# A change to a kernel

A Trainium2 kernel in raw Bass. Each change is traced through the code before it is run; then its result is given, and at the end why.

## The inputs

From the reference program:

~~~python
D_MODEL = 1024
BATCH = 1
SEQ = 256
DEPTH = 1
CHUNK = 64
N_MIXERS = 3
PLE_DIM = 256
D_FF = 4 * D_MODEL
NORM_EPS = 1e-6
SSM_GROUP = 16
SSM_GROUPS = D_MODEL // SSM_GROUP
SSM_STATE = 64
DT_MIN = 1e-3
DT_MAX = 1e-1
CONV_WIDTH = 3
FOX_HEAD_DIM = 64
FOX_HEADS = D_MODEL // FOX_HEAD_DIM
Q_BLOCK = 128
N_SSM_LAYERS = len(range(0, DEPTH, N_MIXERS))
N_CONV_LAYERS = len(range(1, DEPTH, N_MIXERS))
N_FOX_LAYERS = len(range(2, DEPTH, N_MIXERS))
DEPTH_2 = 2
GRID_W = 64
CTX_LEN = 256
HEAD_DIM = 64
BRANCH_WIDTH = D_MODEL // 2
FOURIER_GROUP_DIM = 64
FOURIER_GROUPS = BRANCH_WIDTH // FOURIER_GROUP_DIM
CONV_WIDTH_2 = BRANCH_WIDTH
CONV_KERNEL = 31
GQA_Q_HEADS = BRANCH_WIDTH // HEAD_DIM
GQA_GROUP = 4
GQA_KV_HEADS = GQA_Q_HEADS // GQA_GROUP
DIFF_QK_DIM = HEAD_DIM
DIFF_V_DIM = 2 * HEAD_DIM
DIFF_HEADS = BRANCH_WIDTH // DIFF_V_DIM
N_BRANCH = 4
FFN_HIDDEN = -(-8 * D_MODEL // (3 * 256)) * 256
ROPE_BASE = 10000.0
AXIS_ROT_DIM = HEAD_DIM // 2
EPS = 1e-6
def setup_inputs(seed=0):
    out = dict(first_inputs(seed))
    for name, value in second_inputs(seed + 1).items():
        if name != "x":
            out[name + "_2"] = value
    return out
def setup_inputs(seed=0):
    import zlib
    import numpy as np
    out = dict(_drawn_inputs(seed))
    spreads = {}
    factors = {'norm_ple': 8.0,
     'ssm_lam_re': 8.0,
     'ssm_lam_im': 2.874,
     'ssm_log_dt': 2.889,
     'ssm_b_re': 3.976,
     'ssm_b_im': 3.963,
     'ssm_c_re': 4.088,
     'ssm_c_im': 3.996,
     'norm_mix_2': 8.0,
     'conv_b_2': 8.0,
     'conv_ln_g_2': 8.0,
     'conv_ln_b_2': 8.0,
     'q_norm_2': 8.0,
     'k_norm_2': 8.0,
     'lam_q1_2': 4.267,
     'lam_k1_2': 3.067,
     'lam_q2_2': 3.862,
     'lam_k2_2': 5.504,
     'diff_norm_2': 8.0,
     'norm_ffn_2': 6.947,
     'final_norm_2': 2.908}
    for name, (base, spread) in spreads.items():
        noise = np.random.default_rng([zlib.crc32(name.encode()), seed]).standard_normal(out[name].shape)
        drawn = base * np.exp(spread * noise) if base else spread * noise
        out[name] = __import__('jax').numpy.asarray(drawn.astype(out[name].dtype))
    for name, factor in factors.items():
        out[name] = (out[name] * factor).astype(out[name].dtype)
    return out
~~~

## The kernel

This version passes the check below. Parts that the changes do not touch are left out, as marked.

~~~python
from contextlib import ExitStack
import numpy as np
import concourse.bass as bass
from concourse import mybir
F32 = mybir.dt.float32
F32R = mybir.dt.float32r
I32 = mybir.dt.int32
ALU = mybir.AluOpType
ACT = mybir.ActivationFunctionType
AX_X = mybir.AxisListType.X
P = 128
D = 1024
KD = D // P
SEQ = 256
CTX = 256
EPS = 1e-6
LN_EPS = 1e-5
FF1 = 4096
GROUPS, GH, STATE = 64, 16, 64
CH = 8
NCH = SEQ // CH
PAIRS = GROUPS // 2
# ... lines 23 to 31 left out
C_ID, C_DFT, C_DIM, C_ROPE, C_EYE, C_SEL, C_END = 0, 128, 640, 896, 1024, 1040, 1072
C_REP, C_CHK, C_ALL = 1072, 1200, 1216
REP, CHK = 128, 256
# ... lines 35 to 61 left out
        self.eng, self.sem, self.n = eng, sem, 0
    def add(self, ins):
        ins.then_inc(self.sem, 1)
        self.n += 1
        return ins
    def value(self):
        return self.n
    def wait(self):
        self.eng.wait_ge(self.sem, self.value())
# ... lines 71 to 75 left out
def build(nc, A, out, spill):
    ctx = ExitStack()
    with ctx:
# ... lines 79 to 91 left out
        def sem(name):
            return ctx.enter_context(nc.semaphore(name))
        const = sb("const", [P, C_END])
        ones = sb("ones", [P, P])
# ... lines 96 to 100 left out
        x, x_at, _ = at("x", [P, KD, SEQ + CTX])
# ... lines 102 to 109 left out
        ident = const[:, C_ID:C_ID + P]
        gb = ctx.enter_context(nc.psum_tensor("gb", [P, 4, 512], F32))
        mb = ctx.enter_context(nc.psum_tensor("mb", [P, 4, 512], F32))
        def area(start, limit):
            o = [start]
            def take(name, shape, dt=F32):
                t, _, e = at(name, shape, dt, offset=o[0])
# ... lines 117 to 122 left out
        xnat = part_a("xnat", [P, 2, D])
        vnat = at("vnat", [P, 4, P], F32, offset=arena0 + 32768)[0]
        cnat = part_a("cnat", [P, 2, 4, P])
        lnat = part_a("lnat", [PAIRS, 4, P])
        part_b = area(arena0, arena0 + 32768)
        F = part_b("F", [P, 2, 8, 2, CH, GH])
        V = part_b("V", [P, NCH, 2, PAIRS])
        w1 = part_b("w1", [P, 4, 2, P])
# ... lines 131 to 136 left out
        sq = part_c("sq", [P, D])
        tE = sq
        gnat = part_c("gnat", [GROUPS, GH])
        grep = part_c("grep", [GROUPS, CH, GH])
        ss = part_c("ss", [P, 4, 2])
        chk = part_c("chk", [P, 2, GH])
        fac = part_c("fac", [P, GROUPS + NCH])
        sine = part_c("sine", [P, 1])
        part_w = area(arena0 + 32768 + 16384, arena0 + 65536)
        Bb = part_w("Bb", [P, 2, PAIRS, GH])
# ... lines 147 to 150 left out
        E = part_d("E", [P, PAIRS, 2, CH, GH])
        toep_at = part_d.mark[0]
        toep = part_d("toep", [P, CH, GROUPS, GH])
        Fg = [F[:, 0], F[:, 1], F2, E[:, 24:32]]
        h32 = at("h32", [NCH, CH, D], F32, offset=arena1)[0]
# ... lines 156 to 158 left out
        S = part_d("S", [P, NCH, 2, PAIRS])
# ... lines 160 to 230 left out
        fhl = part_h("fhl", [P, FH, SEQ + CTX], F32R)
        s_const = sem("identity_loaded")
        s_small = sem("selectors_loaded")
        s_tab = sem("tables_loaded")
        s_pw = sem("powers_ready")
# ... lines 236 to 242 stand in the diff
        s_vt = sem("vectors_transposed")
        s_ct5 = sem("c_transposed")
        s_vc = sem("vectors_copied")
        s_Ctc = sem("c_copied")
        s_lc = sem("lambda_copied")
        s_th = sem("silu_tanh_ready")
        s_gr = sem("mixer_gain_spread")
        s_chk = sem("rstd_by_chunk_ready")
        s_fp5 = sem("factors_multiplied")
        s_fac = sem("factors_copied")
        s_F0 = sem("F_row_zero_copied")
        s_h32 = [sem(f"x_by_chunk_loaded{j}") for j in range(CH // 2)]
# ... lines 255 to 263 left out
        s_act = sem("act_step")
        s_dve = sem("dve_step")
        s_pool = sem("pool_step")
        s_ones = sem("ones_set")
        s_xt = sem("x_transposed")
# ... lines 269 to 277 left out
        s_ss = sem("squares_summed")
        s_U = sem("U_transposed")
# ... lines 280 to 313 left out
        s_x1 = sem("residual_added")
# ... lines 315 to 356 left out
        s_mx = sem("mixed_pair_complete")
        s_mh = sem("mixed_hi")
        s_ml = sem("mixed_lo")
        s_ft = sem("ffn_tanh")
# ... lines 361 to 367 stand in the diff
        s_Bb = sem("b_scaled")
        s_mod = sem("modulation_ready")
        s_res = sem("residual_complete")
        s_squ = sem("square_summed")
# ... lines 372 to 379 left out
        glu = A["ssm_w_glu"][0]
        m1, m2 = A["mlp_w1"][0], A["mlp_w2"][0]
        plw, plg = A["ple_w"][0], A["ple_gate_w"][0]
        wada = A["w_ada_2"]
# ... lines 384 to 387 left out
        p_glu = phase("glu", 8, 4, lambda it, j: cols(glu, it * 512 + (j // 2) * 256 + (0 if j % 2 else D)),
# ... lines 389 to 397 left out
        for l in range(LAYERS):
            win, wf = A["w_in_2"][l], [A[n][l] for n in ("w_four_2", "w_conv_2", "w_gqa_2", "w_diff_2")]
            f1, f3, f2, wo = A["w_ffn1_2"][l], A["w_ffn3_2"][l], A["w_ffn2_2"][l], A["w_out_2"][l]
# ... lines 401 to 404 left out
            def branch(b, l=l, win=win, wf=wf, q=q):
                q["b", b] = phase(f"branch{b}{l}", 8, 4,
                                  lambda it, j: cols(wf[b], it * 512 + (j // 2) * 256) if j % 2 else
                                  cols(win, it * 512 + (COL["gate"] + b * D + (j // 2) * 256)),
# ... lines 409 to 485 left out
        def load(sp, g):
            if g >= RING:
                last = RINGSEQ[g - RING]
                if last[0] == "ada":
                    sp.wait_ge(ada_used, last[1] + 1)
                else:
                    sp.wait_ge(w_ready, 2 * (last[1].m0 + last[2] + 1))
            now = RINGSEQ[g]
            if now[0] == "ada":
                l, b = divmod(now[1], ADA)
                sp.dma_start(rawv(g % RING, KD), cols(wada[l], b * 256)).then_inc(landed[g % RING], 16)
            else:
# ... lines 498 to 503 left out
                sp.dma_start(rawv(g % RING, p.kts[j], p.cols), p.src(it, j)).then_inc(landed[g % RING], 16)
        def toep_dma(sp):
            sp.wait_ge(s_T0, 1)
            sp.wait_ge(s_Kc, 2)
            for j in range(CH - 1):
                low = GH * (CH - 1 - j)
                sp.dma_start(toep[low:P, j, :, :], toep[0:P - low, CH - 1, :, :]).then_inc(s_T, 16)
# ... lines 511 to 519 left out
        ada_acc = [gb[:, 3, 0:256], mb[:, 2, 0:256], mb[:, 3, 0:256], mb[:, 2, 0:256]]
        ada_out = [gb[:, 3, 256:320], mb[:, 2, 256:320], mb[:, 3, 256:320], mb[:, 2, 320:384]]
        def ada_block(pe, n):
            i, (n0, n1) = next((i, g) for i, g in enumerate(GROUPS_ADA) if g[0] <= n < g[1])
# ... lines 524 to 532 left out
        def ada_copy(act, i):
            act.wait_ge(ada_used, GROUPS_ADA[i][1])
            act.wait_ge(s_at, i)
            nc.scalar.copy(adat[:, :], ada_acc[i]).then_inc(s_ac, 1)
        def ada_select(pe, i):
            pe.wait_ge(s_ac, i + 1)
            for b in range(2):
                ins = nc.tensor.matmul(ada_out[i][:, 32 * b:32 * b + 32], adat[:, b * P:b * P + P],
                                       const[:, C_SEL:C_END], start=True, stop=True)
# ... lines 542 to 544 left out
        def _(sp):
            sp.dma_start(const[:, 0:C_DFT], A["consts"][:, 0:C_DFT]).then_inc(s_const, 16)
            vec = [(0, "b_ada_2", 96), (96, "norm_mix", 8), (104, "norm_ffn", 8), (112, "norm_ple", 8),
                   (120, "norm_final", 8)]
            vec3 = [("norm_mix_2", 16), ("norm_ffn_2", 16), ("final_norm_2", 8), ("conv_b_2", 8),
                    ("conv_ln_g_2", 8), ("conv_ln_b_2", 8), ("c_2", 8), ("c_ctx_2", 8), ("diff_norm_2", 2)]
            def rows(name):
                a = A[name]
                if len(a.shape) == 2:
                    a = a.rearrange("l n -> (l n)")
# ... lines 555 to 560 stand in the diff
            nd = 0
            for r, n, k in vec:
                sp.dma_start(vnat[r:r + k, 0, :], rows(n)).then_inc(s_vnat, 16)
                nd += 1
            for l in range(LAYERS):
                sp.dma_start(vnat[0:TAPS * 4, 1 + l, :],
                             A["conv_w_2"][l].rearrange("k (t p) -> (k t) p", p=P)).then_inc(s_vnat, 16)
                nd += 1
            r = 0
            for n, k in vec3:
                sp.dma_start(vnat[r:r + k, 3, :], rows(n)).then_inc(s_vnat, 16)
# ... lines 572 to 574 left out
            for g in range(len(RINGSEQ)):
                if g == TABLES_AT:
                    sp.wait_ge(s_fp5, 1)
                    sp.dma_start(const[:, C_DFT:C_EYE], A["consts"][:, C_DFT:C_EYE]).then_inc(s_tab, 16)
                if g == TOEP_AT:
                    toep_dma(sp)
                for l in range(LAYERS):
                    here = x[:, :, 0:layer_T(l)]
                    if g == L2[l]["zf"].g[1]:
                        sp.wait_ge(s_xf, l + 1)
                        sp.dma_start(spill[:, :, 0:layer_T(l)], here).then_inc(s_xs, 16)
                    if g == L2[l]["b", 3].g[6]:
                        sp.wait_ge(s_xs, 16 * (l + 1))
                        sp.wait_ge(s_ott, l + 1)
                        sp.dma_start(here, spill[:, :, 0:layer_T(l)]).then_inc(s_xd, 16)
                load(sp, g)
            sp.wait_ge(s_out, 16 * 2)
        def unit_view(p, j, T):
            return gb[:, 2 * unit(p, j)[0], 0:T]
        def tview(p, j, nt):
            b = 2 * unit(p, j)[0]
            return gb[:, b:b + 2, :].rearrange("p b (t n) -> p (b t) n", n=256)[:, 0:nt, :]
# ... lines 597 to 612 left out
        def split_hi(act, g, h):
# ... lines 614 to 618 left out
            nc.scalar.copy(split_half(wh, p, j, h), raw_half(p, it, j, h)).then_inc(hi_ready, 1)
# ... lines 620 to 629 left out
        def gemm_act(act, p, evac, before=None, tail=None, split_first=True):
# ... lines 631 to 663 left out
        NORMS = [(1, SEQ, True), (1, SEQ, True)]
# ... lines 665 to 670 left out
        SIX = {n: i + 1 for i, n in enumerate((0, 1, 2, 4, 5, 7, 8))}
        LAST = {0: 1, 1: 2, 2: 3, 4: 4, 5: 6, 7: 7, 8: 9}
        def squares_act(act, n, ring):
            T = SEQ if n == 2 else NORMS[n][1]
            act.wait_ge(s_sp, SIX[n])
            if n in (5, 8):
                act.wait_ge(s_xr, LAST[n] - 1)
                nc.scalar.activation(ring[:, 0, 0:T], x[:, 6, 0:T], ACT.Square)
                act.wait_ge(s_xr, LAST[n])
                nc.scalar.activation(ring[:, 1, 0:T], x[:, 7, 0:T], ACT.Square).then_inc(s_sq, 1)
            else:
                act.wait_ge(s_xr, LAST[n])
                nc.scalar.activation(ring[:, 0:2, 0:T], x[:, 6:8, 0:T], ACT.Square).then_inc(s_sq, 1)
        def norm_act(act, n, src, ring, ready=None):
            kt, T, _ = NORMS[n]
            for k in range(kt):
# ... lines 687 to 689 left out
                nc.scalar.activation(ring[:, k % 4, 0:T], src(k), ACT.Square).then_inc(s_sq, 1)
        def first_norm_pe(pe, late):
            pe.wait_ge(s_sp, SIX[2])
            for t in range(2):
                ts = slice(t * P, t * P + P)
                for i in range(2):
                    nc.tensor.matmul(mb[:, t, 0:1], sqr[:, 2 + i, ts], ones[:, 0:1], start=(i == 0), stop=False)
                nc.tensor.matmul(mb[:, t, 1:2], wsq[:, ts], ones[:, 0:1], start=False, stop=False)
# ... lines 698 to 704 left out
            for t in range(2):
                for i in range(2):
                    nc.tensor.matmul(mb[:, t, 2:3], cxsq[:, 2 + i, t * P:t * P + P], ones[:, 0:1],
                                     start=(i == 0), stop=False)
                for i in range(4):
                    sq = (sqr[:, i, SEQ:SEQ + CTX] if i < 2 else cxsq2[:, i - 2, :])[:, t * P:t * P + P]
# ... lines 711 to 716 stand in the diff
            ins.then_inc(s_rb, 1)
            pe.wait_ge(s_dg1, 1)
# ... lines 719 to 728 stand in the diff
                pe.wait_ge(s_sp, SIX[n])
                for t in range(T // P):
                    for i in range(2):
                        nc.tensor.matmul(mb[:, t, 0:1], ring[:, 2 + i, t * P:t * P + P], ones[:, 0:1],
                                         start=(i == 0), stop=False)
                pe.wait_ge(s_sq, sq0[n] + 1)
                for t in range(T // P):
                    for i in range(2):
                        ins = nc.tensor.matmul(mb[:, t, 0:1], ring[:, i, t * P:t * P + P], ones[:, 0:1],
                                               start=False, stop=(i == 1))
                ins.then_inc(s_squ, 1)
            for k in range(kt if kt > 1 else 0):
                pe.wait_ge(s_sq, sq0[n] + k + 1)
                for t in range(T // P):
                    ins = nc.tensor.matmul(mb[:, t, 0:1], ring[:, k % 4, t * P:t * P + P], ones[:, 0:1],
                                           start=(k == 0), stop=(k == kt - 1))
                ins.then_inc(s_squ, 1)
        def norm_spread_pe(pe, n, dg):
            T = NORMS[n][1]
            pe.wait_ge(s_dg, n + 1)
            for t in range(T // P):
                ins = nc.tensor.matmul(mb[:, 0, t * P:t * P + P], dg[:, t, :], ident, start=True, stop=True)
            ins.then_inc(s_rb, 1)
        def rsqrt(T1, ms, y, t, ib, total, scale, eps, wide=None):
            def step(ins):
                T1.add(ins)
                T1.wait()
            v = nc.vector
            if total is not None:
                step(v.tensor_scalar(ms, total, scale, eps, ALU.mult, ALU.add))
            step(v.tensor_scalar(ib.bitcast(I32), ms.bitcast(I32), 1, None, ALU.arith_shift_right))
            step(v.tensor_scalar(y.bitcast(I32), ib.bitcast(I32), -1.0, 1597463007.0, ALU.mult, ALU.add))
            for i in range(3):
                step(v.tensor_tensor(t, y, y, ALU.mult))
                step(v.scalar_tensor_tensor(t, t, -0.5, ms, ALU.mult, ALU.mult))
                if i == 2 and wide is not None:
                    t, y = (a.unsqueeze(2).to_broadcast([P, a.shape[1], P]) for a in (t, y))
                    T1.add(v.scalar_tensor_tensor(wide, t, 1.5, y, ALU.add, ALU.mult))
                    return
                step(v.scalar_tensor_tensor(y, t, 1.5, y, ALU.add, ALU.mult))
# ... lines 769 to 788 left out
        def rms_head_dve(dve, T1, n, dg, count, eps):
            kt, T, _ = NORMS[n]
# ... lines 791 to 798 left out
            dve.sem_inc(s_dg, 1)
        def first_rms_dve(dve, T1):
# ... lines 801 to 818 left out
            dve.sem_inc(s_dg, 1)
            T1.add(v.tensor_tensor(dg1[:, 0:2, :], wide, y[:, :, 0:1].to_broadcast([P, 2, P]), ALU.mult))
            T1.wait()
            dve.sem_inc(s_dg1, 1)
# ... lines 823 to 833 left out
        def squares(T1, ring, f, nf, ts, more=None):
            if f >= 6:
                T1.wait()
                T1.eng.sem_inc(s_xr, 1)
# ... lines 838 to 855 left out
        def operand_act(act, n, ring, shift=None):
            _, T, _ = NORMS[n]
            for k in range(KD):
                act.wait_ge(s_xn, op0[n] - KD + k + 1)
                if shift is None:
                    nc.scalar.copy(xh[:, k, 0:T], ring[:, k % 4, 0:T]).then_inc(s_xh, 1)
# ... lines 862 to 866 left out
        def norm_dve(dve, T1, n, gain, ring, dg, in_place=False, shift=None):
            _, T, _ = NORMS[n]
# ... lines 869 to 901 left out
        ITEMS = []
# ... lines 903 to 942 left out
        def exponential(act, n, c):
# ... lines 944 to 946 left out
            nc.scalar.activation(probs[:, c % PROBS, 0:nk(n)], gb[:, c % 4, 0:nk(n)], ACT.Exp,
                                 bias=mx[:, 0, c % 8:c % 8 + 1], scale=1.0,
                                 accum_out=mx[:, 1, c % 8:c % 8 + 1]).then_inc(s_ex, 1)
# ... lines 950 to 973 left out
        def grouped_pe(pe, l):
# ... lines 975 to 989 left out
            for i in range(len(mine) + LAG + 1):
                if i < len(mine):
                    _, _, t, h, keys, c0 = ITEMS[mine[i][0]]
# ... lines 993 to 1005 left out
        def grouped_act(act, l):
            mine = pairs(l)
            def copies(n, e):
# ... lines 1009 to 1012 left out
                nc.scalar.copy(gprobt[:, (2 * g + e) % 4, 0:nk(n)], mb[:, n % 2, 0:nk(n)]).then_inc(s_tc, 1)
            for i in range(len(mine) + LAG + 1):
# ... lines 1015 to 1020 left out
                if i >= LAG + 1:
                    n0 = mine[i - LAG - 1][0]
                    _, _, t, h, _, _ = ITEMS[n0]
                    g = pair_index(n0)
                    act.wait_ge(s_go, g + 1)
                    nc.scalar.copy(brh[:, h // 2, t * P:t * P + P], mb[:, 2 + g % 2, 0:P]).then_inc(s_gh, 1)
        def grouped_dve(dve, D1, l):
            mine = pairs(l)
            v = nc.vector
            for i in range(len(mine) + LAG + 2):
# ... lines 1031 to 1035 left out
                if i >= LAG + 2:
                    n0 = mine[i - LAG - 2][0]
                    _, _, t, h, _, _ = ITEMS[n0]
# ... lines 1039 to 1050 left out
        def diff_pe(pe, l):
# ... lines 1052 to 1063 left out
            for i in range(len(mine) + 3):
                if i < len(mine):
                    _, _, t, h, keys, c0 = ITEMS[mine[i]]
# ... lines 1067 to 1081 left out
        def diff_act(act, l):
            mine = items(l, "d")
            for i in range(len(mine) + 3):
# ... lines 1085 to 1089 left out
                if 2 <= i < len(mine) + 2:
# ... lines 1091 to 1094 left out
                    nc.scalar.copy(probt[:, n % 2, 0:nk(n)], mb[:, n % 2, 0:nk(n)]).then_inc(s_tc, 1)
                if i >= 3:
                    n = mine[i - 3]
                    _, _, t, h, _, _ = ITEMS[n]
                    act.wait_ge(s_om, diff_index(n) + 1)
                    nc.scalar.copy(dq[:, t, h * P:h * P + P], mb[:, 2 + n % 2, 0:P]).then_inc(s_on, 1)
# ... lines 1101 to 1124 left out
        def heads_act(act, l, name, nt, more=None, ahead_of=None):
            p = L2[l][name]
            def evac(it, j):
# ... lines 1128 to 1145 left out
                elif name == "zf":
                    nc.scalar.copy(dst[:, 0:nt:2], src[:, 0:nt:2]).then_inc(s_zc, 1)
# ... lines 1148 to 1263 left out
        def branch4(pe, l, b, before=None):
# ... lines 1265 to 1297 left out
        def transposes_pe(pe, l, kind, i0, i1):
            if i0 == 0:
                pe.wait_ge(s_qn, 2 * l + (1 if kind == "g" else 2))
            for i in range(i0, i1):
                src, hi, lo, w, ntk, _ = tlist(l, kind)[i]
# ... lines 1303 to 1349 left out
        def layer_act(act, l):
# ... lines 1351 to 1354 left out
            if l == 0:
                for k, name in enumerate(("q_norm_2", "k_norm_2")):
                    act.dma_start(qkg[:, :, k, :], A[name].partition_broadcast(P)).then_inc(s_qkg, 16)
                for k, name in enumerate(("lam_q1_2", "lam_k1_2", "lam_q2_2", "lam_k2_2")):
                    act.dma_start(lamv[:, k, :].rearrange("p (l n) -> p l n", l=LAYERS),
                                  A[name].partition_broadcast(P)).then_inc(s_qkg, 16)
            gemm_act(act, q["cv"], pair_tanh(act, q["cv"], T, th2))
            if l == 0:
                act.wait_ge(s_lm, 1)
                nc.scalar.activation(st[:, 0, 4:8], st[:, 0, 0:4], ACT.Exp).then_inc(s_le, 1)
# ... lines 1365 to 1368 left out
            def dft_hi(s_):
# ... lines 1370 to 1372 left out
                for f in range(4):
                    nc.scalar.copy(brh[:, f, s_ * SEQ:(s_ + 1) * SEQ], mb[:, f, 0:SEQ]).then_inc(s_brh, 1)
# ... lines 1375 to 1458 left out
        def modulation_part(dve, D1, i):
# ... lines 1460 to 1468 left out
            dve.sem_inc(s_mod, 1)
# ... lines 1470 to 1479 left out
        def lambda_sums(dve, D1):
# ... lines 1481 to 1488 left out
            dve.sem_inc(s_lm, 1)
# ... lines 1490 to 1499 left out
        def layer_dve(dve, D1, l):
# ... lines 1501 to 1522 left out
            dve.sem_inc(s_xf, 1)
# ... lines 1524 to 1643 left out
            def beside_0(pair):
# ... lines 1645 to 1650 left out
                if pair == 2:
                    D1.wait()
                    dve.sem_inc(s_qn, 1)
# ... lines 1654 to 1690 left out
            dve.sem_inc(s_cy, 1)
# ... lines 1692 to 1705 left out
            dve.sem_inc(s_qn, 1)
# ... lines 1707 to 1718 left out
            dve.sem_inc(s_qv, 1)
# ... lines 1720 to 1726 left out
            def merge_heads():
# ... lines 1728 to 1744 left out
                dve.sem_inc(s_oh, 1)
# ... lines 1746 to 1775 left out
            for half in range(2):
                for i in range(1 + half):
                    p, f0 = q["f1", half, i], ffn_pair0(l, half, i)
                    t0 = 4 * 2 * i if half else 0
                    for it in range(p.n // p.body):
                        for j in range(0, p.body, 2):
# ... lines 1782 to 1789 left out
                            dve.sem_inc(drained[unit(p, j + 1)[0]], 1)
                            dve.sem_inc(s_fp, 1)
# ... lines 1792 to 1798 left out
            dve.sem_inc(s_res, 1)
# ... lines 1800 to 1803 left out
                dve.wait_ge(s_brh, n + f + 1)
                nc.vector.scalar_tensor_tensor(dqTl[:, f, 0:T], mb[:, f, 0:T], dgain[:, l:l + 1],
                                               dqTh[:, f, 0:T].bitcast(F32), ALU.mult, ALU.subtract)\
                    .then_inc(s_brl, 1)
# ... lines 1808 to 1821 stand in the diff
            A1.add(nc.scalar.activation(sm[:, 3, :], sm[:, 2, :], ACT.Exp))
            A1.wait()
# ... lines 1824 to 1870 stand in the diff
            act.wait_ge(s_vc, 1)
            act.wait_ge(s_vz, 2)
            A1.add(nc.scalar.activation(sc[:, :, 30:31], vecs[:, V_C:V_C + 8].rearrange("p (k o) -> p k o", o=1),
                                        ACT.Tanh, scale=0.5))
            A1.add(nc.scalar.activation(sc[:, :, 31:32], vecs[:, V_CC:V_CC + 8].rearrange("p (k o) -> p k o", o=1),
                                        ACT.Tanh, scale=0.5))
            A1.wait()
            act.sem_inc(s_th, 1)
            def v_copy(r):
                act.wait_ge(s_w1u, 8 * (r + 1))
                nc.scalar.copy(V[:, :, :, 8 * r:8 * r + 8].rearrange("p c r q -> p q r c"),
                               mb[:, r, :].rearrange("p (q r c) -> p q r c", r=2, c=NCH)).then_inc(s_Vc, 1)
            f_row_zero(2)
            f_row_zero(3)
            for q in range(PAIRS):
# ... lines 1886 to 1888 left out
                nc.scalar.copy(w1[:, q % 4, :, :], gb[:, 1 + q % 2, 0:256].rearrange("p (r m) -> p r m", r=2))\
# ... lines 1890 to 1893 left out
            for i, banks in enumerate((gb[:, 1:3, :], mb[:, 2:4, :])):
                act.wait_ge(s_KT, i + 1)
                nc.scalar.copy(KT[:, 2 * i:2 * i + 2, :, :], banks.rearrange("p b (r n) -> p r b n", r=2))\
                    .then_inc(s_KTc, 1)
            act.wait_ge(s_K, 1)
            lags = toep[:, CH - 1, :, :].rearrange("p (q b) h -> p b q h", b=2)
            for b in range(2):
                nc.scalar.copy(lags[:, b, :, :], mb[:, b, :].rearrange("p (q h) -> p q h", h=GH)).then_inc(s_Kc, 1)
            def gelu_square(d):
                act.wait_ge(s_yv, d + 1)
                nc.scalar.activation(gl[:, d % 2, 1, :], gl[:, d % 2, 0, :], ACT.Square).then_inc(s_y2, 1)
# ... lines 1905 to 1924 left out
            act.dma_start(pnat[:, :, :], A["p"][0, 0].rearrange("(a p) d -> p a d", p=P)).then_inc(s_p, 16)
            operand_act(act, 0, sqr)
            def relu(it, j):
# ... lines 1928 to 1931 left out
                nc.scalar.copy(hidh[:, slice(it * 8 + 2 * j, it * 8 + 2 * j + 2), :], two(pr, j % 2, SEQ)).then_inc(s_rq, 1)
# ... lines 1933 to 1936 left out
            nc.scalar.copy(pth[:, :, :], gb[:, 3, :].rearrange("p (k t) -> p k t", k=2)).then_inc(s_ph, 1)
            act.dma_start(cxnat[:, :, :], A["ctx_2"][0].rearrange("(a p) d -> p a d", p=P)).then_inc(s_cx, 16)
            operand_act(act, 1, sqr)
            def context_copy(it, j):
# ... lines 1941 to 1943 left out
                if 4 * it + j in (5, 7):
                    act.wait_ge(s_cxt, i + 1)
                    nc.scalar.copy(x[:, 4 * i:4 * i + 4, SEQ:SEQ + CTX],
                                   mb[:, 0:2, :].rearrange("p b (k t) -> p (b k) t", k=2)).then_inc(s_cxc, 1)
                if 4 * it + j == 7:
                    act.wait_ge(s_cxc, 2)
                    for i, dst in enumerate((sqr[:, 0:2, SEQ:SEQ + CTX], cxsq2[:, :, :])):
                        nc.scalar.activation(dst, x[:, 4 + 2 * i:6 + 2 * i, SEQ:SEQ + CTX], ACT.Square)\
# ... lines 1952 to 1957 left out
            for a in range(2):
                act.wait_ge(s_ot, a + 1)
                nc.scalar.copy(onat[:, a, :], mb[:, 2 * a:2 * a + 2, :].rearrange("p b n -> p (b n)")).then_inc(s_oc, 1)
# ... lines 1961 to 1963 left out
        def _(pool):
            nc.gpsimd.memset(vnat[:, :, :], 0.0).then_inc(s_vz, 1)
            nc.gpsimd.memset(ones[:, :], 1.0).then_inc(s_ones, 1)
            nc.gpsimd.memset(sc[:, :, :], 0.0).then_inc(s_vz, 1)
            nc.gpsimd.memset(Ct[:, :, :, GH:], 0.0).then_inc(s_vz, 1)
            pool.wait_ge(s_lnat, 16 * 3)
            for ri, name in enumerate(("ssm_b_re", "ssm_b_im")):
# ... lines 1971 to 1981 stand in the diff
            def pstep(ins):
                P1.add(ins)
                P1.wait()
            g_ = nc.gpsimd
            pool.wait_ge(s_pw, 1)
            pstep(g_.tensor_copy(aP[:, 1, :, :], pw[:, CH, :, :]))
            for n, lo in ((1, 2), (2, 3), (4, 5)):
                k = lo - 1 if n == 1 else n
                br, bi = (aP[:, k, ri, :].unsqueeze(1).to_broadcast([P, n, PAIRS]) for ri in range(2))
# ... lines 1991 to 1999 left out
            pool.sem_inc(s_aP, 1)
            pool.wait_ge(s_U, 1)
            nc.gpsimd.memset(toep[:, 0:CH - 1, :, :], 0.0).then_inc(s_T0, 1)
# ... lines 2003 to 2007 left out
            pool.sem_inc(s_sc, 1)
            pool.wait_ge(s_S, 1)
            for p in phases:
                if p is L2[0]["cv"]:
# ... lines 2012 to 2023 left out
                    pool.sem_inc(s_cq, 1)
# ... lines 2025 to 2092 left out
        def _(pe):
            pe.wait_ge(s_const, 16)
            pe.wait_ge(s_ones, 1)
            pe.wait_ge(s_lnat, 16 * 3)
            for a in range(2):
                nc.tensor.transpose(mb[:, 1, 32 * a:32 * a + 32], lnat[:, a, :], ident[0:PAIRS, 0:PAIRS])
            pe.wait_ge(s_ldt, 1)
            nc.tensor.transpose(mb[:, 1, 64:96], lnat[:, 2, :], ident[0:PAIRS, 0:PAIRS]).then_inc(s_lt, 1)
            pe.wait_ge(s_xnat, 16)
            for k in range(KD):
                for a in range(2):
# ... lines 2104 to 2121 stand in the diff
            pe.wait_ge(s_chk, 1)
            for a in range(2):
                c = 256 + GROUPS + GH * a
                ins = nc.tensor.matmul(gb[:, 0, c:c + GH], const[:, REP:CHK], chk[:, a, :], start=True, stop=True)
            ins.then_inc(s_fp5, 1)
            pe.wait_ge(s_vnat, 16 * NVEC)
            for a in range(4):
                ins = nc.tensor.transpose(gb[:, 1, a * P:a * P + P], vnat[:, a, :], ident)
            ins.then_inc(s_vt, 1)
            pe.wait_ge(s_small, 32)
            pe.wait_ge(s_vc, 1)
            def w1_transposes(q):
                if q % 8 == 0:
                    pe.wait_ge(s_F, q // 8 + 1)
                    pe.wait_ge(s_F0, 2 * (q // 8 + 1))
                if q >= 2:
                    pe.wait_ge(s_w1, q - 1)
                for ri in range(2):
                    ins = nc.tensor.transpose(gb[:, 1 + q % 2, ri * P:ri * P + P],
                                              Fg[q // 8][:, q % 8, ri, :, :], ident)
                ins.then_inc(s_w1t, 1)
            lo_, hi_ = slice(0, 64), slice(64, 128)
            def v_products(q):
                pe.wait_ge(s_w1, q + 1)
                for ri in range(2):
                    for g in range(2):
                        c = (q % 8) * 64 + ri * 32
                        ins = nc.tensor.matmul(mb[64 * g:64 * g + 64, q // 8, c:c + NCH],
                                               w1[:, q % 4, ri, 64 * g:64 * g + 64], U[:, 2 * q + g, :],
# ... lines 2151 to 2200 left out
            pe.wait_ge(s_T, 16 * (CH - 1))
# ... lines 2202 to 2289 left out
        def _(dve):
# ... lines 2291 to 2302 left out
            dve.wait_ge(s_lnat, 16 * 3)
            v.tensor_copy(lnat[:, 2, :].rearrange("p (g s) -> p g s", g=2),
                          lnat[:, 3, 0:2].unsqueeze(2).to_broadcast([PAIRS, 2, STATE])).then_inc(s_ldt, 1)
# ... lines 2306 to 2321 left out
            dve.sem_inc(s_ang, 1)
# ... lines 2323 to 2329 left out
            def powers(t):
                for n, lo in ((1, 2), (2, 3), (4, 5)):
                    k = lo - 1 if n == 1 else n
                    fac_ = [t[:, k, ri, :].unsqueeze(1).to_broadcast([P, n, PAIRS]) for ri in range(2)]
# ... lines 2334 to 2336 left out
            dve.sem_inc(s_pw, 1)
# ... lines 2338 to 2343 left out
            D1.add(v.tensor_tensor(sm[:, 17, :], ni, lr, ALU.mult))
            D1.add(v.tensor_tensor(sm[:, 18, :], sm[:, 12, :], li, ALU.mult))
            step(v.tensor_tensor(sm[:, 13, :], sm[:, 13, :], sm[:, 14, :], ALU.add))
            D1.add(v.reciprocal(sm[:, 19, :], sm[:, 13, :]))
            D1.add(v.tensor_tensor(sm[:, 15, :], sm[:, 15, :], sm[:, 16, :], ALU.add))
# ... lines 2349 to 2361 stand in the diff
                 tE[:, 0:PAIRS * GH].rearrange("p (q h) -> p q h", h=GH))
            dve.sem_inc(s_Bb, 1)
            def outer(dst, j0, r, low, op0, op1):
                q = slice(8 * r, 8 * r + 8)
                pj = [pw[:, j0:j0 + CH, ri, q][:, 0:dst[0].shape[2]].rearrange("p j q -> p q j").unsqueeze(3)
                      .to_broadcast([P, 8, dst[0].shape[2], GH]) for ri in range(2)]
                lw = [low[:, ri, q, 0:GH].unsqueeze(2).to_broadcast([P, 8, dst[0].shape[2], GH]) for ri in range(2)]
                tmp = tE[:, 0:8 * dst[0].shape[2] * GH].rearrange("p (q j h) -> p q j h", q=8, h=GH)
                for ri, op in ((0, op0), (1, op1)):
                    D1.add(v.tensor_tensor(dst[ri], pj[0], lw[ri], ALU.mult))
                    step(v.tensor_tensor(tmp, pj[1], lw[1 - ri], ALU.mult))
                    step(v.tensor_tensor(dst[ri], dst[ri], tmp, op))
# ... lines 2374 to 2379 stand in the diff
                outer([Fg[r][:, :, ri, 1:CH, :] for ri in range(2)], 1, r, Bb, ALU.subtract, ALU.add)
                dve.sem_inc(s_F, 1)
            def e_group(r):
                if r == 1:
                    dve.wait_ge(s_K, 1)
                if r == 3:
# ... lines 2386 to 2392 stand in the diff
            step(v.tensor_tensor(Ug, mb[:, :, :].rearrange("p b (g c) -> p (b g) c", c=NCH),
                                 fac[:, 0:GROUPS].unsqueeze(2).to_broadcast([P, GROUPS, NCH]), ALU.mult))
            step(v.tensor_tensor(Ug, Ug, fac[:, GROUPS:GROUPS + NCH].unsqueeze(1).to_broadcast([P, GROUPS, NCH]),
                                 ALU.mult))
            dve.sem_inc(s_Uc, 1)
# ... lines 2398 to 2402 left out
            dve.wait_ge(s_small, 32)
            dve.wait_ge(s_Db, 16)
            v.tensor_tensor(Db, Db, const[0:GH, C_EYE:C_SEL].unsqueeze(1).unsqueeze(1)
                            .to_broadcast([GH, 4, 16, GH]), ALU.mult).then_inc(s_sk, 1)
            D1.add(v.memset(S[:, 0, :, :], 0.0))
            dve.wait_ge(s_aP, 1)
            for i, n in enumerate((1, CH)):
# ... lines 2410 to 2415 left out
            def advance(nxt, cur, add, i, n):
                t = tS[:, 0:n, :, :]
                ar = aP[:, (1, CH)[i], 0, :].unsqueeze(1).unsqueeze(1).to_broadcast([P, n, 2, PAIRS])
                ai = aS[:, i, :, :].unsqueeze(1).to_broadcast([P, n, 2, PAIRS])
# ... lines 2420 to 2454 left out
            dve.sem_inc(s_S, 1)
# ... lines 2456 to 2484 left out
            def gated_residual(p, T, more=None):
# ... lines 2486 to 2503 left out
                dve.sem_inc(s_res, 1)
# ... lines 2505 to 2530 left out
            dve.sem_inc(s_res, 1)
# ... lines 2532 to 2542 left out
            dve.sem_inc(s_res, 1)
# ... lines 2544 to 2549 left out
def kernel(**inputs):
# ... lines 2551 to 2553 left out
    arrays, A = {}, {}
    for name in _INS + ["consts"]:
        a = np.ascontiguousarray(shape_constants() if name == "consts" else inputs[name])
        arrays[f"in_{name}"] = a
        A[name] = nc.dram_tensor(f"in_{name}", a.shape, mybir.dt.from_np(a.dtype), kind="ExternalInput").ap()
# ... lines 2559 to 2563 left out
~~~

## The check

Each version is built for the chip and then run in the instruction-level simulator with its race detector on. The run must end, and the outputs must be finite and agree with the reference within bounds. A version can fail by a data race, a semaphore race, a deadlock, NaN or inf, wrong values, a read of memory that it has not written, or a refusal by the build. The simulator fills memory that was never written with NaN and refuses most reads of bytes that still belong to an earlier tile.

## Change 1, to the kernel above

~~~diff
--- before.py
+++ after.py
@@ -236,7 +236,7 @@
         s_aP = sem("chunk_powers_ready")
         s_lnat = sem("lambda_loaded")
         s_vnat = sem("vectors_loaded")
-        s_gn = sem("mixer_gain_loaded")
+        s_gn = sem("mixer_gain_and_imaginary_c_loaded")
         s_Db = sem("skip_gain_loaded")
         s_Bn = sem("b_loaded")
         s_lt = sem("lambda_transposed")
@@ -361,7 +361,7 @@
         s_fp = sem("ffn_product")
         s_fh = sem("ffn_hi")
         s_fl = sem("ffn_lo")
-        s_cnat = sem("c_loaded")
+        s_cnat = sem("real_c_loaded")
         s_xnat = sem("x_loaded")
         s_vz = sem("vectors_cleared")
         s_ldt = sem("log_dt_spread")
@@ -555,6 +555,15 @@
                 return a.rearrange("(r p) -> r p", p=P)
             sp.dma_start(lnat[:, 0, :], A["ssm_lam_re"][0].rearrange("(q g) p -> q (g p)", g=2)).then_inc(s_lnat, 16)
             sp.wait_ge(s_lnat, 16 * 3)
+            xc = A["x"][0].rearrange("(c j) d -> j c d", j=CH)
+            sp.dma_start(xnat[:, :, :], A["x"][0].rearrange("(a p) d -> p a d", p=P)).then_inc(s_xnat, 16)
+            for j in range(CH):
+                sp.dma_start(h32[:, CH - 1 - j, :], xc[j]).then_inc(s_h32[j // 2], 16)
+            c_im = A["ssm_c_im"][0].rearrange("(r q g) h p -> r g q h p", r=4, g=2)
+            for r in range(4):
+                for g in range(2):
+                    sp.dma_start(cnat[:, 1, r, 64 * g:64 * g + 64], c_im[r, g]).then_inc(s_gn, 16)
+            sp.dma_start(gnat[:, :], A["norm_mix"][0].rearrange("(g h) -> g h", h=GH)).then_inc(s_gn, 16)
             sp.dma_start(const[:, C_EYE:C_END], A["consts"][:, C_EYE:C_END]).then_inc(s_small, 16)
             sp.dma_start(const[:, REP:CHK + GH], A["consts"][:, C_REP:C_ALL]).then_inc(s_small, 16)
             sp.wait_ge(s_vz, 1)
@@ -711,6 +720,7 @@
                     ins = nc.tensor.matmul(mb[:, t, 2:3], sq, ones[:, 0:1], start=False, stop=(i == 3))
             ins.then_inc(s_squ, 1)
             late()
+            unused_products(5)
             pe.wait_ge(s_dg, 3)
             for t in range(4):
                 ins = nc.tensor.matmul(mb[:, 0, t * P:t * P + P], ones[:, :], dg2[:, t, :], start=True, stop=True)
@@ -719,10 +729,17 @@
             for t in range(2):
                 ins = nc.tensor.matmul(mb[:, 1, t * P:t * P + P], ones[:, :], dg1[:, t, :], start=True, stop=True)
             ins.then_inc(s_rb1, 1)
+            unused_products(2)
+        def unused_products(n):
+            for _ in range(n):
+                nc.tensor.matmul(gb[:, 2, 0:2 * P], ones[:, :], ones[:, :].unsqueeze(1).to_broadcast([P, 2, P]),
+                                 start=True, stop=True)
         def norm_pe(pe, n, ring, dg, late=lambda: None):
             norm_sums_pe(pe, n, ring)
             late()
+            unused_products(5 if n > 1 else 1)
             norm_spread_pe(pe, n, dg)
+            unused_products(3)
         def norm_sums_pe(pe, n, ring):
             kt, T, _ = NORMS[n]
             if kt == 1:
@@ -1808,14 +1825,10 @@
         @block.scalar
         def _(act):
             A1 = Tally(act, s_act)
-            xc = A["x"][0].rearrange("(c j) d -> j c d", j=CH)
             act.dma_start(lnat[:, 3, 0:2], A["ssm_log_dt"][0].rearrange("(q g) -> q g", g=2)).then_inc(s_lnat, 16)
             act.dma_start(lnat[:, 1, :], A["ssm_lam_im"][0].rearrange("(q g) p -> q (g p)", g=2)).then_inc(s_lnat, 16)
-            act.wait_ge(s_lnat, 16 * 3)
-            act.dma_start(gnat[:, :], A["norm_mix"][0].rearrange("(g h) -> g h", h=GH)).then_inc(s_gn, 16)
-            act.dma_start(xnat[:, :, :], A["x"][0].rearrange("(a p) d -> p a d", p=P)).then_inc(s_xnat, 16)
-            for j in range(CH):
-                act.dma_start(h32[:, CH - 1 - j, :], xc[j]).then_inc(s_h32[j // 2], 16)
+            act.wait_ge(s_ones, 1)
+            A1.add(nc.scalar.activation(sine[:, :], ones[:, 0:1], ACT.Exp))
             act.wait_ge(s_lt, 1)
             nc.scalar.copy(sm[:, 0:3, :], mb[:, 1, 0:96].rearrange("p (a q) -> p a q", a=3)).then_inc(s_lc, 1)
             act.wait_ge(s_lc, 1)
@@ -1824,47 +1837,47 @@
             act.sem_inc(s_dt, 1)
             act.wait_ge(s_mag, 1)
             A1.add(nc.scalar.activation(sm[:, 6, :], sm[:, 4, :], ACT.Exp))
-            act.wait_ge(s_const, 16)
-            A1.add(nc.scalar.activation(sine[:, :], ident[:, 0:1], ACT.Sin))
+            A1.wait()
+            A1.add(nc.scalar.activation(sine[:, :], ones[:, 0:1], ACT.Sin))
             act.wait_ge(s_ang, 1)
             A1.add(nc.scalar.activation(sm[:, 7, :], sm[:, 5, :], ACT.Sin))
             A1.add(nc.scalar.activation(sm[:, 8, :], sm[:, 5, :], ACT.Sin, scale=0.5))
             A1.wait()
             act.sem_inc(s_sin, 1)
-            act.wait_ge(s_gn, 16)
-            nc.scalar.copy(grep[:, :, :], gnat[:, :].unsqueeze(1).to_broadcast([GROUPS, CH, GH])).then_inc(s_gr, 1)
             act.wait_ge(s_xnat, 16)
             for a in range(2):
                 if a:
                     A1.wait()
-                A1.add(nc.scalar.activation(sq[:, :], xnat[:, a, :], ACT.Square, accum_out=ss[:, 0, a:a + 1]))
+                A1.add(nc.scalar.activation(w1[:, :, :, :].rearrange("p a r m -> p (a r m)"), xnat[:, a, :], ACT.Square,
+                                            accum_out=ss[:, 0, a:a + 1]))
             A1.wait()
             act.sem_inc(s_ss, 1)
+            act.wait_ge(s_xt, 1)
+            nc.scalar.copy(x[:, :, 0:SEQ], gb[:, :, :].rearrange("p b (k t) -> p (b k) t", k=2)).then_inc(s_x1, 1)
             for j in range(CH):
                 if j % 2 == 0:
                     act.wait_ge(s_h32[j // 2], 32)
                 nc.scalar.copy(xg[:, :, CH - 1 - j, :], h32[:, CH - 1 - j, :].rearrange("p (g h) -> p g h", h=GH))\
                     .then_inc(s_xg, 1)
-                if j == 3:
+            def f_row_zero(r):
+                act.wait_ge(s_Bb, 1)
+                if r < 2:
                     act.wait_ge(s_xt, 1)
-                    nc.scalar.copy(x[:, :, 0:SEQ], gb[:, :, :].rearrange("p b (k t) -> p (b k) t", k=2))\
-                        .then_inc(s_x1, 1)
+                if r == 1:
+                    act.wait_ge(s_ct5, 1)
+                if r == 3:
+                    act.wait_ge(s_U, 1)
+                for ri in range(2):
+                    nc.scalar.copy(Fg[r][:, :, ri, 0, :], Bb[:, ri, 8 * r:8 * r + 8, :]).then_inc(s_F0, 1)
+            act.wait_ge(s_gn, 16 * 9)
+            nc.scalar.copy(grep[:, :, :], gnat[:, :].unsqueeze(1).to_broadcast([GROUPS, CH, GH])).then_inc(s_gr, 1)
+            f_row_zero(0)
             act.wait_ge(s_ct5, 1)
             act.wait_ge(s_vz, 3)
             nc.scalar.copy(Ct[:, 0, :, 0:GH], gb[:, 2, :].rearrange("p (q h) -> p q h", h=GH)).then_inc(s_Ctc, 1)
             nc.scalar.mul(Ct[:, 1, :, 0:GH], gb[:, 3, :].rearrange("p (q h) -> p q h", h=GH), -1.0).then_inc(s_Ctc, 1)
             act.wait_ge(s_fp5, 1)
             nc.scalar.copy(fac[:, :], gb[:, 0, 256:256 + GROUPS + NCH]).then_inc(s_fac, 1)
-            def f_row_zero(r):
-                act.wait_ge(s_Bb, 1)
-                if r < 2:
-                    act.wait_ge(s_xt, 1)
-                    act.wait_ge(s_ct5, 1)
-                if r == 3:
-                    act.wait_ge(s_U, 1)
-                for ri in range(2):
-                    nc.scalar.copy(Fg[r][:, :, ri, 0, :], Bb[:, ri, 8 * r:8 * r + 8, :]).then_inc(s_F0, 1)
-            f_row_zero(0)
             f_row_zero(1)
             act.wait_ge(s_vt, 1)
             nc.scalar.copy(vecs[:, :], gb[:, 1, 0:480]).then_inc(s_vc, 1)
@@ -1971,11 +1984,10 @@
                 bn = A[name][0].rearrange("(q g) p h -> (g p) q h", g=2)
                 for r in range(2):
                     pool.dma_start(Bn[:, ri, 16 * r:16 * r + 16, :], bn[:, 16 * r:16 * r + 16, :]).then_inc(s_Bn, 16)
-            for ri, name in enumerate(("ssm_c_re", "ssm_c_im")):
-                c5 = A[name][0].rearrange("(r q g) h p -> r g q h p", r=4, g=2)
-                for r in range(4):
-                    for g in range(2):
-                        pool.dma_start(cnat[:, ri, r, 64 * g:64 * g + 64], c5[r, g]).then_inc(s_cnat, 16)
+            c_re = A["ssm_c_re"][0].rearrange("(r q g) h p -> r g q h p", r=4, g=2)
+            for r in range(4):
+                for g in range(2):
+                    pool.dma_start(cnat[:, 0, r, 64 * g:64 * g + 64], c_re[r, g]).then_inc(s_cnat, 16)
             pool.dma_start(Db, A["ssm_d"][0].rearrange("(k g h) -> k g h", k=4, h=GH)
                            .partition_broadcast(GH)).then_inc(s_Db, 16)
             P1 = Tally(pool, s_pool)
@@ -2104,18 +2116,19 @@
                     ins = nc.tensor.transpose(gb[:, k // 2, (k % 2) * 256 + a * P:(k % 2) * 256 + a * P + P],
                                               xnat[:, a, k * P:k * P + P], ident)
             ins.then_inc(s_xt, 1)
+            pe.wait_ge(s_x1, 1)
+            pe.wait_ge(s_cnat, 16 * 8)
+            pe.wait_ge(s_gn, 16 * 9)
+            for ri in range(2):
+                for r in range(4):
+                    ins = nc.tensor.transpose(gb[:, 2 + ri, r * P:r * P + P], cnat[:, ri, r, :], ident)
+            ins.then_inc(s_ct5, 1)
             pe.wait_ge(s_lc, 1)
             pe.wait_ge(s_xg, CH)
             for g in range(GROUPS):
                 ins = nc.tensor.transpose(mb[:, g // 16, (g % 16) * NCH:(g % 16) * NCH + NCH],
                                           xg[:, g, :, :], ident[0:NCH, 0:NCH])
             ins.then_inc(s_U, 1)
-            pe.wait_ge(s_x1, 1)
-            pe.wait_ge(s_cnat, 16 * 16)
-            for ri in range(2):
-                for r in range(4):
-                    ins = nc.tensor.transpose(gb[:, 2 + ri, r * P:r * P + P], cnat[:, ri, r, :], ident)
-            ins.then_inc(s_ct5, 1)
             pe.wait_ge(s_gr, 1)
             pe.wait_ge(s_small, 32)
             nc.tensor.matmul(gb[:, 0, 256:256 + GROUPS], grep[:, :, :], ident[0:GROUPS, 0:GROUPS], start=True, stop=True)
@@ -2349,13 +2362,6 @@
             step(v.tensor_tensor(sm[:, 17, :], sm[:, 17, :], sm[:, 18, :], ALU.subtract))
             D1.add(v.tensor_tensor(sm[:, 15, :], sm[:, 15, :], sm[:, 19, :], ALU.mult))
             step(v.tensor_tensor(sm[:, 17, :], sm[:, 17, :], sm[:, 19, :], ALU.mult))
-            dve.wait_ge(s_ss, 1)
-            rsqrt(D1, ss[:, 1, :], ss[:, 2, :], ss[:, 3, :], ss[:, 0, :], ss[:, 0, :], 1.0 / D, EPS)
-            dve.wait_ge(s_small, 32)
-            for a in range(2):
-                D1.add(v.tensor_scalar(chk[:, a, :], const[:, CHK:CHK + GH], ss[:, 2, a:a + 1], None, ALU.mult))
-            D1.wait()
-            dve.sem_inc(s_chk, 1)
             dve.wait_ge(s_Bn, 16 * 4)
             cf = [sm[:, k, :].unsqueeze(2).to_broadcast([P, PAIRS, GH]) for k in (15, 17)]
             cmul(Bb[:, 0, :, :], Bb[:, 1, :, :], Bn[:, 0, :, :], Bn[:, 1, :, :], cf[0], cf[1],
@@ -2374,6 +2380,7 @@
             def f_group(r):
                 if r == 0:
                     dve.wait_ge(s_xt, 1)
+                if r == 1:
                     dve.wait_ge(s_ct5, 1)
                 if r == 2:
                     dve.wait_ge(s_vt, 1)
@@ -2386,7 +2393,14 @@
                     dve.wait_ge(s_w1t, PAIRS)
                 outer([E[:, 8 * r:8 * r + 8, ri, :, :] for ri in range(2)], 1, r, Ct, ALU.add, ALU.subtract)
                 dve.sem_inc(s_E, 1)
+            dve.wait_ge(s_ss, 1)
             f_group(0)
+            rsqrt(D1, ss[:, 1, :], ss[:, 2, :], ss[:, 3, :], ss[:, 0, :], ss[:, 0, :], 1.0 / D, EPS)
+            dve.wait_ge(s_small, 32)
+            for a in range(2):
+                D1.add(v.tensor_scalar(chk[:, a, :], const[:, CHK:CHK + GH], ss[:, 2, a:a + 1], None, ALU.mult))
+            D1.wait()
+            dve.sem_inc(s_chk, 1)
             dve.wait_ge(s_U, 1)
             dve.wait_ge(s_fac, 1)
             Ug = U[:, :, :]
~~~

### Trace

1. The hunks in order.
- Renames of `s_gn` and `s_cnat`: labels only.
- sp: gains the `xnat`, `h32`, imaginary `cnat` and `gnat` loads (`s_xnat`, `s_h32`, `s_gn`).
- `first_norm_pe`, `norm_pe`: gain `unused_products`, which writes `gb[:, 2, 0:256]`.
- ACT head: loses those loads and the waits on `s_lnat` and `s_const`; gains an Exp into `sine`.
- ACT middle: squares now land in `w1`; the `x` copy moves ahead of the `xg` copies; `grep` and `f_row_zero(0)` move.
- pool: loads only the real half of `cnat`.
- PE: C transposes into `gb` banks 2 and 3 move ahead of the U transposes.
- DVE: the rstd and `chk` block moves behind `f_group(0)`; `f_group(0)` loses its `s_ct5` wait.

2. Semaphore totals. `s_gn` receives 4 x 2 loads of `c_im` plus `gnat`, so 9 x 16 = 144. Both waits, on ACT and on PE, ask `16 * 9`. `s_cnat` receives 8 x 16 = 128, and PE asks `16 * 8`. `s_xnat` has one load and a wait of 16. Each `s_h32[j // 2]` has two loads and a wait of 32. Since each wait names the full total, several loads sharing one semaphore cannot satisfy it early: the Trainium skill (DMA: Bandwidth & Descriptors) says only the full count means that the data landed. No semaphore race here.

3. sp order. It waits for `s_lnat` 48, which comes from its own load and two ACT loads that nothing precedes. It then issues x, `h32`, `c_im` and `gnat` before `s_vz`. `xc` is now defined beside its only printed uses. The C view is the old expression for one tensor: `c_im[r, g]` has 8 x 16 x 64 elements and the destination is 128 x 64, as the pool loads have. No cast or accumulation is asked, so the HWDGE queue may carry these loads.

4. What does `w1` overlay when the squares write it? It has 4 x 2 x 128 = 1024 floats, equal to D, so the rearranged output matches `xnat[:, a, :]`. In `part_b`, F takes 16384 bytes and V 8192, so `w1` lies at 24576 to 28672 from `arena0`. `part_a` takes 8192 (`xnat`), 4096 (`cnat`) and 2048 (`lnat`), ending 14336 past its start. That start is in left-out lines; the aliasing waits fit `arena0`. `w1` then overlaps none of them, and `vnat` starts at 32768. The two squares are separated by `if a: A1.wait()`, and `A1.wait()` follows both. The printed later writers of `w1` are ACT copies behind that wait. The scratch values are never consumed. Closed.

5. With the squares no longer in `sq`, is `tE` free before `s_ss`? `tE = sq`, and the printed ACT code no longer writes it. The B scaling on DVE may therefore run without `s_ss`. Closed.

6. Overlay of F on the loads. `F[:, 0]` is 2048 floats, bytes 0 to 8192, which is `xnat`. Its readers are the PE transposes (`s_xt`) and the ACT squares (`s_ss`). DVE waits `s_ss` directly before `f_group(0)`, and `s_xt` inside it. ACT writes row zero after its own `A1.wait()` and after `s_xt`. `F[:, 1]` covers 8192 to 16384, hence `cnat` and `lnat`; both `f_group(1)` and `f_row_zero(1)` now wait `s_ct5`. `lnat` is read by earlier PE transposes, which complete before the C transposes. DVE takes j from 1 to 7 and ACT j = 0, so they are disjoint. Every dropped wait was for bytes not touched by group 0.

7. PSUM banks. The x transposes fill all of `gb`. ACT copies `x` after `s_xt`, and PE waits `s_x1` before the C transposes write banks 2 and 3. The U transposes use `mb` after `s_lc`, the event that ends ACT's read of `mb[:, 1]`. The later gain matmul in `gb` bank 0 follows the same `s_x1` wait. ACT may read banks 2 and 3 while PE writes `mb` or `gb` bank 0, which are different banks. `s_vc` comes behind the C copies on ACT, a strict FIFO, so bank 2 is free for the `w1` transposes.

8. Is there a new cycle? PE: `s_xt`, then `s_x1`, `s_ct5`, then `s_xg` 8, `s_U`, then `s_gr`, `s_chk`, `s_fp5`. ACT: `s_ss`, `s_x1`, the `xg` copies, `s_gr`, then `s_Bb`, `s_ct5`, `s_fp5`. DVE: `s_Bb`, then `s_ss`, group 0, `s_chk`, then `s_U` and `s_fac`. `s_Bb` needs `s_Bn` and earlier ACT results, not `s_ss`. `s_chk` needs only `s_ss`, `s_xt` and `s_small`. `s_fac` needs `s_fp5`, which PE gives without waiting on group 0's row. `f_row_zero` is defined before its first call. The sp wait at `TABLES_AT` asks `s_fp5`, behind `s_chk`, so the REP and CHK constants are read before being overwritten. No cycle.

9. `sine`. The Exp reads `ones[:, 0:1]` after `s_ones`; the Sin writes `sine` again after the new `A1.wait()`. Nothing printed reads `sine`. The Sin no longer reads `ident`, so the removed `s_const` wait goes with its reader.

10. `unused_products`: operands. `ones` is [128, 128]; the moving operand is 2 x 128 with a zero step, 256 columns, into 256 fp32 of one bank. This is below 512 columns and stays in PSUM. `ones` is ready from PE's opening wait. It is fp32 with `start` and `stop` set, so the value is a finite 128. The output is flat while the moving operand is three-dimensional; element counts agree.

11. `unused_products`: does another engine still read `gb` bank 2? `unit_view` uses banks 0 and 2, so the preceding phase's evacuation is the suspect. For n = 0, 1, 4, 5, 7, 8, `norm_sums_pe` waits `s_sq`; ACT raised it after `s_xr` at `LAST[n]`, and DVE raises `s_xr` after `T1.wait()` with the last x blocks written. Those evacuations are done. Modulation uses `gb` bank 3 and `mb`, not bank 2. In `first_norm_pe` the square wait is partly left out, yet it is needed for its reads of `sqr`. The next phase's writes to bank 2 come from PE itself in program order, so later readers of that phase get its data.

12. n = 3 and 6 lie outside `SIX`. Whether they go through `norm_pe` or `norm_sums_pe` alone, and what bank 2 then holds, is in left-out lines, as are the `late` callbacks. No printed line shows a conflict there.

13. rstd block. `f_group(0)` ends with `step` and `sem_inc(s_F)`; `rsqrt` then reads `ss[:, 0]` after the `s_ss` wait above it. `chk` is signalled after `D1.wait()`, and PE reads it after `s_chk`. `s_F` 1 and `s_F0` 2 still match the `w1_transposes(0)` wait.

14. Weighing. No printed line yields a fault. The riskiest new access is the dummy write to `gb` bank 2; the `s_sq` wait, resting on `s_xr` after `T1.wait()`, closes it for the norms that can be followed, with the calls for 3 and 6 a remaining doubt (a data race if wrong). Next is the operand shape of the same matmul. The forecast is that the version passes.

Verdict before the run: it passes the check (chance of passing: 80 in 100).

### Result

The version passed the check. It also gave the right result on a Trainium2 chip.

## Why change 1 passed

A near version failed with a data race:

~~~text
RaceCondition: Single-core race (core 0)
WRITE(sq_74) without proper synchronization with prior op WRITE(sq_74) which is Activation instruction #11, but this WRITE is only synchronized with Activation instructions through #9.
Prior Instruction I-783 : ACT Activation wait:S[act_step]>=7 out=[dt.float32@sq_74_set:[[1024, 128], [1, 1024]], dt.float32@ss_77_set+1:[[8, 128], [1, 1]]] in=[dt.float32@xnat_62_set+1024:[[2048, 128], [1, 1024]], 0, 1, 0] func=ActivationFunctionType.Square  update:S[act_step]++1
[cut]
~~~

From that version to this one:

~~~diff
--- before.py
+++ after.py
@@ -1849,5 +1849,6 @@
                 if a:
                     A1.wait()
-                A1.add(nc.scalar.activation(sq[:, :], xnat[:, a, :], ACT.Square, accum_out=ss[:, 0, a:a + 1]))
+                A1.add(nc.scalar.activation(w1[:, :, :, :].rearrange("p a r m -> p (a r m)"), xnat[:, a, :], ACT.Square,
+                                            accum_out=ss[:, 0, a:a + 1]))
             A1.wait()
             act.sem_inc(s_ss, 1)
~~~

The easiest break is the scratch of the two Square activations. `tE = sq`, and the DVE scaling of B takes `tE[:, 0:PAIRS * GH]` as its temporary. In the kernel before the change, `dve.wait_ge(s_ss, 1)` with the rstd block stood ahead of that scaling, so the squares into `sq` were complete first. Change 1 moves that wait to just before `f_group(0)`, behind the scaling.

The new output `w1[:, :, :, :].rearrange("p a r m -> p (a r m)")` keeps this right. It holds 4 x 2 x 128 = 1024 floats, enough for one square, and lies apart from `sq`. By the code, `w1` occupies bytes 24576 to 28672 of `part_b`; its later ACT copies follow `A1.wait()`.

The near version still wrote `sq`. Its message names I-783, the second Square (input at `xnat_62_set+1024`), as a write of `sq_74` that a later write does not wait for: that write is synchronized with Activation only through #9, while the Square is #11. The second instruction is cut; it is likely the DVE write of `tE` in the B scaling. The rule, from the message, is that two overlapping writes of one buffer by different engines need an ordering; the code shows that only `s_ss` gave it.

The trace in hindsight. The forecast was right. Step 5 decided it: it asked whether `tE` is free before `s_ss` and closed that by the squares leaving `sq`; step 4 sized `w1` correctly at 1024 floats.

Step 8 is false in "`s_chk` needs only `s_ss`, `s_xt` and `s_small`": on the DVE queue it also stands behind `dve.wait_ge(s_Bn, 16 * 4)` and the B scaling. No cycle follows, because those Pool loads do not depend on `s_chk`. Step 1 is loose in "ACT head: loses those loads": ACT lost the `xnat`, `h32` and `gnat` loads, while the imaginary `cnat` loads came from the Pool queue.

The start of `part_a` in step 4, the banks of `unit_view` in step 11 and the calls for norms 3 and 6 in step 12 rested on left-out lines. The pass settles the doubts of steps 11, 12 and 14 about the dummy matmul's bank and operand shape for this version.

To carry over. When a wait is moved later on an engine, list the instructions it used to precede and check every buffer they touch, aliases such as `tE = sq` included, for a reader or writer that only that wait had ordered.
